# A change to a kernel

A Trainium2 kernel in Tile. Each change is traced through the code before it is run; then its result is given, and at the end why.

## The inputs

From the reference program:

~~~python
D_MODEL = 2048
BATCH = 1
SEQ = 256
DEPTH = 1
HEAD_DIM = 128
GRID_W = 64
Q_BLOCK = 128
A_Q_HEADS = 8
A_KV_HEADS = 2
A_GROUP = A_Q_HEADS // A_KV_HEADS
B_HEADS = 8
WIN_ROWS_MAX = 8
WIN_COLS = 16
A_WIDTH = A_Q_HEADS * HEAD_DIM
B_WIDTH = B_HEADS * HEAD_DIM
MIX_WIDTH = A_WIDTH + B_WIDTH
A_KV_WIDTH = A_KV_HEADS * HEAD_DIM
IN_WIDTH = A_WIDTH + 2 * A_KV_WIDTH + 3 * B_WIDTH
D_FF = 4 * D_MODEL
PLE_DIM = 256
ROPE_THETA = 10000.0
ROPE_AXIS_DIM = HEAD_DIM // 2
NORM_EPS = 1e-6
CTX_LEN = 256
D_CONV = D_MODEL // 2
CONV_WIDTH = 31
CONV_PAD = (CONV_WIDTH - 1) // 2
D_HGRN = D_MODEL // 2
HGRN_HEAD_DIM = 128
HGRN_HEADS = D_HGRN // HGRN_HEAD_DIM
HGRN_CHUNK = 64
D_FF_2 = 4 * D_MODEL
N_MOD = 6
EPS = 1e-6
D_IN = 5 * D_HGRN + 2 * D_CONV + 2 * D_MODEL
_drawn_inputs = setup_inputs
def setup_inputs(seed=0):
    out = dict(first_inputs(seed))
    for name, value in second_inputs(seed + 1).items():
        if name != "x":
            out[name + "_2"] = value
    return out
def setup_inputs(seed=0):
    import zlib
    import numpy as np
    out = dict(_drawn_inputs(seed))
    spreads = {}
    factors = {'q_norm': 3.73,
     'k_norm': 3.203,
     'pre_ple_norm': 5.635,
     'ctx_2': 8.0,
     'c_ctx_2': 8.0,
     'b_mod_2': 3.637,
     'norm_pre_mix_2': 5.952,
     'norm_post_mix_2': 7.9,
     'norm_pre_mlp_2': 6.643,
     'norm_post_mlp_2': 7.849,
     'conv_dw_b_2': 64.0,
     'conv_ln_g_2': 64.0,
     'conv_ln_b_2': 200.0,
     'hgrn_lb_logits_2': 8.0,
     'hgrn_norm_g_2': 8.0}
    for name, (base, spread) in spreads.items():
        noise = np.random.default_rng([zlib.crc32(name.encode()), seed]).standard_normal(out[name].shape)
        drawn = base * np.exp(spread * noise) if base else spread * noise
        out[name] = __import__('jax').numpy.asarray(drawn.astype(out[name].dtype))
    for name, factor in factors.items():
        out[name] = (out[name] * factor).astype(out[name].dtype)
    return out
~~~

## The kernel

This version passes the check below. Parts that the changes do not touch are left out, as marked.

~~~python
import math
from collections import deque
from contextlib import ExitStack
import numpy as np
import concourse.bacc as bacc
import concourse.bass as bass
import concourse.tile as tile
from concourse import bass_utils, mybir
from concourse._compat import with_exitstack
F32 = mybir.dt.float32
F32R = mybir.dt.float32r
U8 = mybir.dt.uint8
AF = mybir.ActivationFunctionType
ALU = mybir.AluOpType
AX = mybir.AxisListType
P = 128
T = 256
D = 2048
KT = D // P
FF = 8192
NB = 512
HD = 128
EPS = 1e-6
SCALE = 1.0 / math.sqrt(HD)
NEG = -1.0e30
GRID_W = 64
CONV_W = 31
LOOK_DMA = 6
LOOK_SPLIT = 3
CREDIT = 1.4
VEC_A = 16
VEC_M = 102
VEC_C = 14
COLS = {}
def _col_layout():
    off = 0
    for name, n in (
        ("pre_mix_norm", 16), ("pre_mlp_norm", 16), ("pre_ple_norm", 16),
        ("norm_pre_mix_2", 16), ("norm_pre_mlp_2", 16), ("norm_post_mix_2", 16), ("norm_post_mlp_2", 16), ("c_2", 16), ("c_ctx_2", 16),
        ("b_mod_2", 96), ("conv_dw_b_2", 8), ("conv_ln_g_2", 8), ("conv_ln_b_2", 8),
        ("hgrn_norm_g_2", 8), ("hgrn_lb_logits_2", 32), ("conv_dw_w_2", 8 * CONV_W),
    ):
        COLS[name] = (off, n)
        off += n
    return off
NCOLS = _col_layout()
class Lhs:
    def __init__(self):
        self.parts, self.ready = {}, set()
    def put(self, k0, hi, lo):
        for i in range(hi.shape[1]):
            self.parts[k0 + i] = (hi[:, i], lo[:, i])
    def __getitem__(self, kt):
        return self.parts[kt]
class Unit:
    def __init__(self, mode, w, lhs, evac=None, kts=None, first=True, last=True, ps=None, pre=None,
                 half=None, tail=False):
        self.mode, self.w, self.lhs, self.evac = mode, w, lhs, evac
        self.kts = list(kts) if kts is not None else list(range(w.shape[0] // P))
        self.first, self.last, self.pre, self.half, self.tail = first, last, pre, half, tail
        self.ps = ps if ps is not None else {}
@with_exitstack
def tile_two_blocks(ctx: ExitStack, tc: tile.TileContext, a: dict):
    nc = tc.nc
    PS = bass.MemoryType.PSUM
    pool = lambda n, b, **kw: ctx.enter_context(tc.tile_pool(name=n, bufs=b, **kw))
    cp = pool("cp", 1)
    big = pool("big", 6)
    mid = pool("mid", 2)
# ... lines 70 to 79 left out
    ctx.enter_context(tc.manual_schedule())
    act, dve, pool_e, pe = nc.scalar, nc.vector, nc.gpsimd, nc.tensor
    cnt = [0]
    def nm(s):
        cnt[0] += 1
        return f"{s}_{cnt[0]}"
    def slot(dt=F32):
        return big.tile([P, 4096], dt, tag="big", name=nm("big"))
    def slot8(dt=F32):
        return mid.tile([P, 2048], dt, tag="mid", name=nm("mid"))
    def t4(dt=F32):
        return tmp.tile([P, 1024], dt, tag="tmp", name=nm("tmp"))
    def t2():
        return t2p.tile([P, 512], F32, tag="t2", name=nm("t2"))
    def st(n):
        return stp.tile([P, 16], F32, tag="st", name=nm("st"))[:, 0:n]
    def bank():
        return msp.tile([P, 512], F32, tag="ms", name=nm("ms"))
    def lhs16(lhs):
        h, l = slot(F32R), slot(F32R)
        lhs.put(0, h.rearrange("p (k t) -> p k t", t=T), l.rearrange("p (k t) -> p k t", t=T))
        return lhs
    def lhs_pair(lhs, k0, t):
        s = t.rearrange("p (a k t) -> p a k t", a=2, t=T)
        lhs.put(k0, s[:, 0], s[:, 1])
        return s[:, 0], s[:, 1]
    def stt(out, in0, scalar, in1, op0=ALU.mult, op1=ALU.add):
        dve.scalar_tensor_tensor(out, in0, scalar, in1, op0=op0, op1=op1)
    def tt(out, in0, in1, op):
        dve.tensor_tensor(out=out, in0=in0, in1=in1, op=op)
    def ts(out, in0, s1, s2=None, op0=ALU.mult, op1=None):
        if op1 is None:
            dve.tensor_scalar(out, in0, s1, None, op0=op0)
        else:
            dve.tensor_scalar(out, in0, s1, s2, op0=op0, op1=op1)
    def actf(out, in_, func, **kw):
        act.activation(out=out, in_=in_, func=func, **kw)
    def f32(ap):
        return ap.bitcast(F32)
    cols = cp.tile([P, NCOLS], F32, name="cols")
    ident = cp.tile([P, P], F32, name="ident")
    ones = cp.tile([P, P], F32, name="ones")
    hmask = cp.tile([P, 14, 64], U8, name="hmask")
    nhalf = cp.tile([P, 1], F32, name="nhalf")
    modc = cp.tile([P, 128], F32, name="modc")
    silc = cp.tile([P, 32], F32, name="silc")
    lbt = cp.tile([P, 32], F32, name="lbt")
    sblk = cp.tile([P, 64], F32, name="sblk")
    def col(name, i=None):
        o, n = COLS[name]
        return cols[:, o:o + n] if i is None else cols[:, o + i:o + i + 1]
    lanes = {"a": deque(), "b": deque(), "c": deque()}
    credit = [0.0]
    def run_lane(k):
        q = lanes[k]
        if not q:
            return False
        try:
            credit[0] -= next(q[0]) or 0.0
        except StopIteration:
            q.popleft()
            return run_lane(k)
        return True
    def tick():
        credit[0] = max(min(credit[0] + CREDIT, CREDIT), -1.5)
        run_lane("a")
        for k in ("c", "b"):
            if credit[0] > 0:
                run_lane(k)
        n = 3 if len(vops) > 6 else 2
        while vops and n and (credit[0] > 0 or len(vops) > 4):
            vops.popleft()()
            credit[0] -= 0.67
            n -= 1
    def flush(ks="acb"):
        while any(run_lane(k) for k in ks):
            pass
    def need(lhs, kt):
        while kt not in lhs.ready:
            assert any(run_lane(k) for k in "acb"), "operand never made"
    def rms_pow(out, ss, n):
        tmpv = st(out.shape[1])
        ts(tmpv, ss, 1.0 / n, EPS, ALU.mult, ALU.add)
        pool_e.tensor_tensor(out=out, in0=tmpv, in1=nhalf.to_broadcast([P, out.shape[1]]), op=ALU.pow)
    def split_into(lhs, kt, src):
        hi, lo = lhs[kt]
        actf(hi, src, AF.Copy)
        tt(lo, src, f32(hi), ALU.subtract)
    def tr_block(src, b, lhs, s1, b1=None):
        for pr in range(2):
            pb = bank().rearrange("p (j t) -> p j t", j=2)
            for j in range(2):
                kt = 4 * b + 2 * pr + j
                for h in range(2):
                    pe.transpose(pb[:, j, h * P:(h + 1) * P], src[:, h, kt * P:(kt + 1) * P], ident)
            for j in range(2):
                kt = 4 * b + 2 * pr + j
                hi, lo = lhs[kt]
                if b1 is None:
                    actf(hi, pb[:, j], AF.Copy, scale=s1[:, kt:kt + 1])
                    stt(lo, pb[:, j], s1[:, kt:kt + 1], f32(hi), ALU.mult, ALU.subtract)
                else:
                    actf(hi, pb[:, j], AF.Identity, scale=s1[:, kt:kt + 1], bias=b1[:, kt:kt + 1])
                    y = t2()[:, 0:T]
                    if j == 0:
                        ts(y, pb[:, j], s1[:, kt:kt + 1], b1[:, kt:kt + 1], ALU.mult, ALU.add)
                    else:
                        actf(y, pb[:, j], AF.Identity, scale=s1[:, kt:kt + 1], bias=b1[:, kt:kt + 1])
                    tt(lo, y, f32(hi), ALU.subtract)
                lhs.ready.add(kt)
    nsl = lambda w, c0: w[:, c0:c0 + NB]
    subs = []
    def add(u):
        for i in range(0, len(u.kts), 2):
            subs.append((u, i, min(2, len(u.kts) - i)))
    raws, his, los = {}, {}, {}
    def emit_dma(i):
        u, k0, n = subs[i]
        raw = rawp.tile([P, 2, NB], F32, tag="raw", name=nm("raw"))
        r0 = u.kts[k0] * P
        nc.sync.dma_start(out=raw[:, 0:n], in_=u.w[r0:r0 + n * P, :].rearrange("(k p) n -> p k n", p=P))
        raws[i] = raw
    def emit_split(i):
        u, k0, n = subs[i]
        raw = raws.pop(i)
        hi = hip.tile([P, 2, NB], F32R, tag="whi", name=nm("whi"))
        lo = lop.tile([P, 2, NB], F32R, tag="wlo", name=nm("wlo"))
        actf(hi[:, 0:n], raw[:, 0:n], AF.Copy)
        tt(lo[:, 0:n], raw[:, 0:n], f32(hi[:, 0:n]), ALU.subtract)
        his[i], los[i] = hi, lo
    def emit_vec(i):
        u, k0, n = subs[i]
        u.evac(u, raws.pop(i), k0, n)
    def emit_mm(i):
        u, k0, n = subs[i]
        if k0 == 0:
            if u.pre is not None:
                u.pre()
            if u.first:
                u.ps["t"] = accp.tile([P, 1024], F32, tag="acc", name=nm("acc"))
        ps = u.ps["t"]
        held.append((his.pop(i), los.pop(i), [u.kts[k0 + j] for j in range(n)]))
        done = k0 + n == len(u.kts)
        tail = u.tail and k0 + 4 >= len(u.kts)
        if u.mode == "nat":
            for s in range(2):
                if s == 0:
                    nat_mm(u, ps, held[-1:], s)
                elif not tail:
                    nat_mm(u, ps, held, s)
                elif done:
                    u.half(ps, 0)
                    nat_mm(u, ps, held, s)
        else:
            hi, lo, kts = held[0]
            for j, kt in enumerate(kts):
                need(u.lhs, kt)
                xh, xl = u.lhs[kt]
                first, last = u.first and kt == u.kts[0], u.last and kt == u.kts[-1]
                for b in range(4):
                    o = ps[:, b * T:(b + 1) * T]
                    sl = slice(b * P, (b + 1) * P)
                    pe.matmul(o, lhsT=hi[:, j, sl], rhs=xh, start=first and b % 2 == 0, stop=False)
                    pe.matmul(o, lhsT=hi[:, j, sl], rhs=xl, start=False, stop=False)
                    pe.matmul(o, lhsT=lo[:, j, sl], rhs=xh, start=False, stop=last and b % 2 == 1)
        if not tail or done:
            held.clear()
        if done:
            credit[0] -= 1.2
            if u.half is not None:
                if not tail:
                    u.half(ps, 0)
                u.half(ps, 1)
            elif u.evac is not None:
                u.evac(ps)
    held = []
    def nat_mm(u, ps, parts, s):
        o = ps[:, s * NB:(s + 1) * NB]
        sl = slice(s * P, (s + 1) * P)
        for hi, lo, kts in parts:
            for j, kt in enumerate(kts):
                need(u.lhs, kt)
                xh, xl = u.lhs[kt]
                first, last = u.first and kt == u.kts[0], u.last and kt == u.kts[-1]
                pe.matmul(o, lhsT=xh[:, sl], rhs=hi[:, j], start=first, stop=False)
                pe.matmul(o, lhsT=xh[:, sl], rhs=lo[:, j], start=False, stop=False)
                pe.matmul(o, lhsT=xl[:, sl], rhs=hi[:, j], start=False, stop=last)
    rows = lambda ap: ap.rearrange("(s p) d -> p s d", p=P)
    H = {"x": slot().rearrange("p (s d) -> p s d", s=2), "dram": a["x"][0]}
    h, xin = H["x"], rows(a["x"][0])
    def spill():
        H["dram"] = drp.tile([T, D], F32, name=nm("xs"))
        pool_e.dma_start(out=rows(H["dram"]), in_=H["x"])
    def reload():
        H["x"] = slot().rearrange("p (s d) -> p s d", s=2)
        pool_e.dma_start(out=H["x"], in_=rows(H["dram"]))
    nc.sync.dma_start(out=ident, in_=a["ident"])
    nc.scalar.dma_start(out=cols, in_=a["cols"])
    def load_x(b):
        nc.sync.dma_start(out=h[:, :, b * NB:(b + 1) * NB], in_=xin[:, :, b * NB:(b + 1) * NB])
    dve.memset(ones, 1.0)
    dve.memset(nhalf, -0.5)
    lhs_in = lhs16(Lhs())
    def rowtile(dst, src, n):
        pool_e.dma_start(out=dst, in_=src.rearrange("(o n) -> o n", o=1).to_broadcast([P, n]))
    rstd0 = cp.tile([P, 2], F32, name="rstd0")
    rstd1 = cp.tile([P, 2], F32, name="rstd1")
    att = slot()
    qaT = att[:, 0:2048].rearrange("p (h t) -> p h t", h=8)
    kaT = att[:, 2048:2560].rearrange("p (h t) -> p h t", h=2)
    va = att[:, 2560:3072].rearrange("p (s c) -> p s c", s=2)
    tabs = att[:, 3072:4096].rearrange("p (k s d) -> p k s d", k=4, s=2)
    def start_task():
        ss = st(8)
        for b in range(4):
            tr_block(h, b, lhs_in, col("pre_mix_norm"))
            yield 0.0
        for b in range(4):
            for s in range(2):
                actf(t2(), h[:, s, b * NB:(b + 1) * NB], AF.Square, accum_out=ss[:, s * 4 + b:s * 4 + b + 1])
            if b == 1:
                yield 0.0
        s2 = st(2)
        dve.tensor_reduce(out=s2, in_=ss.rearrange("p (s b) -> p s b", s=2), axis=AX.X, op=ALU.add)
        rms_pow(rstd0, s2, D)
        yield 0.0
    def prep_task():
        for _ in range(8):
            yield 0.0
        silu_c()
        yield 0.1
        lg = col("hgrn_lb_logits_2").rearrange("p (d l h) -> p d l h", d=2, l=2)
        mx, e0, e1 = st(16), st(16), st(16)
        v = lambda x: x.rearrange("p (d h) -> p d h", d=2)
        tt(v(mx), lg[:, :, 0], lg[:, :, 1], ALU.max)
        tt(v(e0), lg[:, :, 0], v(mx), ALU.subtract)
        tt(v(e1), lg[:, :, 1], v(mx), ALU.subtract)
        actf(e0, e0, AF.Exp)
        actf(e1, e1, AF.Exp)
        tt(e1, e1, e0, ALU.add)
        dve.reciprocal(out=e1, in_=e1)
        tt(lbt[:, 0:16], e0, e1, ALU.mult)
        ts(lbt[:, 16:32], lbt[:, 0:16], -1.0, 1.0, ALU.mult, ALU.add)
        yield 0.6
        hm = t4()[:, 0:896].rearrange("p (l t) -> p l t", l=14)
        pool_e.dma_start(out=hm, in_=a["hmask"])
        for _ in range(4):
            yield 0.0
        dve.tensor_copy(hmask, hm)
        yield 1.0
        cs = t2().rearrange("p (k s d) -> p k s d", k=2, s=2)
        pool_e.dma_start(out=cs, in_=a["rope"])
        gq = t2()
        pool_e.dma_start(out=gq, in_=a["qkn"].rearrange("(o k) d -> o (k d)", o=1).to_broadcast([P, 512]))
        gq = gq.rearrange("p (k o d) -> p k o d", k=4, o=1)
        for _ in range(4):
            yield 0.0
        for k in range(4):
            tt(tabs[:, k], cs[:, k % 2], gq[:, k].to_broadcast([P, 2, HD]), ALU.mult)
        S["tabs"] = True
        yield 1.5
    lanes["a"].append(start_task())
    lanes["b"].append(prep_task())
    mixT = lhs16(Lhs())
    def ev_scaled(dst, ps, rstd):
        for s in range(2):
            actf(dst[:, s], ps[:, s * NB:(s + 1) * NB], AF.Copy, scale=rstd[:, s:s + 1])
    def norm_rope_task(nat, c0, nh, tab, dstT, key):
        x = nat[:, :, c0:c0 + nh * HD].rearrange("p s (h d) -> p s h d", d=HD)
        rot = t4().rearrange("p (s c) -> p s c", s=2)[:, :, 0:nh * HD].rearrange("p s (h d) -> p s h d", d=HD)
        tt(rot, x, x, ALU.mult)
        ss, rs = st(2 * nh), st(2 * nh)
        dve.tensor_reduce(out=ss.rearrange("p (s h) -> p s h", s=2), in_=rot, axis=AX.X, op=ALU.add)
        rms_pow(rs, ss, HD)
        yield 2.4
        rsb = rs.rearrange("p (s h o) -> p s h o", s=2, o=1)
        while "tabs" not in S:
            yield 0.0
        for s in range(2):
            tt(x[:, s], x[:, s], rsb[:, s].to_broadcast([P, nh, HD]), ALU.mult)
        yield 1.2
        cg, sg = tabs[:, tab], tabs[:, tab + 1]
        for s in range(2):
            xv = x[:, s].rearrange("p h (r i d) -> p h r i d", r=2, i=2)
            rv = rot[:, s].rearrange("p h (r i d) -> p h r i d", r=2, i=2)
            sv = sg[:, s].rearrange("p (o r i d) -> p o r i d", o=1, r=2, i=2)
            for i in range(2):
                tt(rv[:, :, :, i], xv[:, :, :, 1 - i], sv[:, :, :, i].to_broadcast([P, nh, 2, 32]), ALU.mult)
        yield 1.4
        for s in range(2):
            tt(x[:, s], x[:, s], cg[:, s:s + 1].to_broadcast([P, nh, HD]), ALU.mult)
            tt(x[:, s], x[:, s], rot[:, s], ALU.add)
        yield 2.4
        yield from tr_heads(nat, c0, nh, dstT, key)
    def tr_heads(nat, c0, nh, dstT, key):
        yield 0.0
        for p0 in range(0, nh, 2):
            pb = bank().rearrange("p (j t) -> p j t", j=2)
            for j in range(2):
                for s in range(2):
                    c = c0 + (p0 + j) * HD
                    pe.transpose(pb[:, j, s * P:(s + 1) * P], nat[:, s, c:c + HD], ident)
            actf(dstT[:, p0:p0 + 2], pb, AF.Copy)
            if p0 + 2 >= nh:
                S[key] = True
            yield 0.0
    def heads_task(hs, keys):
        n = len(hs)
        pt, ptT = {}, {}
        while any(k not in S for k in keys):
            yield 0.0
        for i in range(n + 2):
            if i >= 2:
                kt, _, _, v, _ = hs[i - 2]
                po = bank()[:, 0:T]
                w = ptT.pop(i - 2)
                for ks in range(2):
                    pe.matmul(po, lhsT=v[:, ks], rhs=w[:, ks], start=ks == 0, stop=ks == 1)
                split_into(mixT, kt, po)
                mixT.ready.add(kt)
            if 1 <= i <= n:
                w = pt.pop(i - 1)
                pb = bank().rearrange("p (k t) -> p k t", k=2)
                for ks in range(2):
                    for s in range(2):
                        pe.transpose(pb[:, ks, s * P:(s + 1) * P], w[:, s, ks * P:(ks + 1) * P], ident)
                wT = t2().rearrange("p (k t) -> p k t", k=2)
                actf(wT, pb, AF.Copy)
                ptT[i - 1] = wT
            if i < n:
                kt, qT, kT, v, bias = hs[i]
                pb = bank().rearrange("p (s k) -> p s k", s=2)
                for s in range(2):
                    pe.matmul(pb[:, s], lhsT=qT[:, s * P:(s + 1) * P], rhs=kT, start=True, stop=True)
                w = t2().rearrange("p (s k) -> p s k", s=2)
                src, sc = pb, SCALE
                if bias is not None:
                    row = lambda z: z.rearrange("p s (r c) -> p (s r) c", c=GRID_W)
                    stt(row(w), row(pb), SCALE, row(bias)[:, :, ::-1], ALU.mult, ALU.add)
                    src, sc = w, 1.0
                mx, sm = st(2), st(2)
                dve.tensor_reduce(out=mx, in_=src, axis=AX.X, op=ALU.max)
                ts(mx, mx, -sc)
                for s in range(2):
                    actf(w[:, s], src[:, s], AF.Exp, scale=sc, bias=mx[:, s:s + 1], accum_out=sm[:, s:s + 1])
                dve.reciprocal(out=sm, in_=sm)
                for s in range(2):
                    ts(w[:, s], w[:, s], sm[:, s:s + 1])
                pt[i] = w
            yield 1.5 if bias is None else 2.1
        S["heads", hs[0][0]] = True
    nats = {}
    def ev_qa(u):
        def f(ps):
            nat = t4().rearrange("p (s c) -> p s c", s=2)
            ev_scaled(nat, ps, rstd0)
            lanes["c"].append(norm_rope_task(nat, 0, 4, 0, qaT[:, 4 * u:4 * u + 4], ("q", u)))
        return f
    def ev_kva(ps):
        nat = t4().rearrange("p (s c) -> p s c", s=2)
        ev_scaled(nat, ps, rstd0)
        dve.tensor_copy(va, nat[:, :, 256:512])
        lanes["c"].append(norm_rope_task(nat, 0, 2, 2, kaT, "ka"))
        lanes["b"].append(heads_task([(i, qaT[:, i], kaT[:, i // 4], va[:, :, (i // 4) * HD:(i // 4 + 1) * HD], None)
                                      for i in range(8)], [("q", 0), ("q", 1), "ka"]))
    grp = {}
    def ev_b(g, which):
        def f(ps):
            if which == 0:
                while g == 1 and ("heads", 0) not in S:
                    assert run_lane("c") or run_lane("b")
                s = slot()
                grp[g] = dict(q=s[:, 0:1024].rearrange("p (h t) -> p h t", h=4),
                              k=s[:, 1024:2048].rearrange("p (h t) -> p h t", h=4),
                              v=s[:, 2048:3072].rearrange("p (s c) -> p s c", s=2),
                              m=s[:, 3072:3584].rearrange("p (s k) -> p s k", s=2))
                b8 = slot8()
                grp[g]["b"] = b8.rearrange("p (h s k) -> p h s k", h=4, s=2)
                t = a["bias_flip"]
                bv = b8.rearrange("p (h s r c) -> p h s r c", h=4, s=2, r=4)
                for hh in range(4):
                    for s in range(2):
                        for rl in range(2):
                            src = bass.AP(t.tensor, t.offset + (4 * g + hh) * 465 + (7 - 2 * s - rl) * 31 + 15 - 63,
                                          [[1, 64], [31, 4], [1, 64]])
                            pool_e.dma_start(out=bv[rl * 64:rl * 64 + 64, hh, s], in_=src)
                pool_e.dma_start(out=grp[g]["m"], in_=a["wmask"])
            gd = grp[g]
            if which == 2:
                ev_scaled(gd["v"], ps, rstd0)
                for hh in range(4):
                    tt(gd["b"][:, hh], gd["b"][:, hh], gd["m"], ALU.add)
                lanes["b"].append(heads_task([(8 + 4 * g + i, gd["q"][:, i], gd["k"][:, i],
                                               gd["v"][:, :, i * HD:(i + 1) * HD], gd["b"][:, i]) for i in range(4)],
                                             [(g, 0), (g, 1)]))
                return
            nat = t4().rearrange("p (s c) -> p s c", s=2)
            ev_scaled(nat, ps, rstd0)
            lanes["c"].append(tr_heads(nat, 0, 4, gd["q" if which == 0 else "k"], (g, which)))
        return f
    w_o = a["w_o"][0]
    S = {}
    def new_mix():
        S["mix"] = slot().rearrange("p (s d) -> p s d", s=2)
        S["ss"] = st(8)
    def sq_gain(nb, s, src, after):
        actf(t2(), src, AF.Square, accum_out=S["ss"][:, s * 4 + nb:s * 4 + nb + 1])
        tt(S["blk"][nb][:, s], src, S["gain", nb], ALU.mult)
        if after is not None:
            after(s)
    def set_blocks(mix, last=None):
        S["blk"] = [mix[:, :, nb * NB:(nb + 1) * NB] for nb in range(4)]
        if last is not None:
            S["blk"][3] = last
    def ev_mix(nb, after=None):
        def f(ps, s):
            if nb == 0 and s == 0:
                new_mix()
                set_blocks(S["mix"])
            sq_gain(nb, s, ps[:, s * NB:(s + 1) * NB], after)
        return f
    def resid_rs(s, scale=None):
        s1, rs = st(1), st(1)
        dve.tensor_reduce(out=s1, in_=S["ss"][:, s * 4:s * 4 + 4], axis=AX.X, op=ALU.add)
        if scale is not None:
            q = st(1)
            tt(q, scale[:, s:s + 1], scale[:, s:s + 1], ALU.mult)
            tt(s1, s1, q, ALU.mult)
            tt(s1, s1, q, ALU.mult)
        rms_pow(rs, s1, D)
        if scale is not None:
            tt(rs, rs, q, ALU.mult)
        return rs
    def upd(rs, b, s, dst=None):
        x = H["x"][:, s, b * NB:(b + 1) * NB]
        stt(x if dst is None else dst, S["blk"][b][:, s], rs, x, ALU.mult, ALU.add)
    def after_resid(lhs, gcol, rstd_out, scale=None):
        def f(s):
            rs = resid_rs(s, scale)
            if s == 0:
                for b in range(4):
                    upd(rs, b, s)
            else:
                lhs16(lhs)
                upd(rs, 0, s)
                upd(rs, 1, s)
                lanes["a"].append(task(rs))
        def task(rs):
# ... lines 528 to 530 left out
            for b in range(4):
                tr_block(x, b, lhs, gcol)
                if b < 2:
                    upd(rs, b + 2, 1)
# ... lines 535 to 541 left out
        return f
    def after_mod(lhs, sc0, sh0, dst, gname, ahead=None, lane="a"):
        ss, rs2 = st(8), st(2)
        def sums(s, b):
            sl = slice(b * NB, (b + 1) * NB)
            actf(t2(), H["x"][:, s, sl], AF.Square, accum_out=ss[:, s * 4 + b:s * 4 + b + 1])
        def rstd(s):
            s1 = st(1)
            dve.tensor_reduce(out=s1, in_=ss[:, s * 4:s * 4 + 4], axis=AX.X, op=ALU.add)
            rms_pow(rs2[:, s:s + 1], s1, D)
        def scale(s, b):
            sl = slice(b * NB, (b + 1) * NB)
            ts(S["mix"][:, s, sl], H["x"][:, s, sl], rs2[:, s:s + 1])
        def f(s):
            if s == 0 and ahead is not None:
                ahead()
            rs = resid_rs(s)
            if s == 0:
                for b in range(4):
                    upd(rs, b, s)
            else:
                lhs16(lhs)
                lanes[lane].append(task(rs))
        def task(rs):
# ... lines 566 to 574 left out
            for b in range(4):
                scale(0, b)
            rstd(1)
            scale(1, 0)
            yield 2.2
            for b in range(4):
                if b < 3:
                    scale(1, b + 1)
                tr_block(S["mix"], b, lhs, dst, modc[:, sh0:sh0 + 16])
                yield 2.4
            spill()
            yield 0.0
        return f
    def load_row(src, nb):
        t = t2()
        rowtile(t, src[nb * NB:(nb + 1) * NB], NB)
        S["gain", nb] = t
    u_lhs = Lhs()
    psA, psB = {}, {}
    def mlp(w_up, w_dn, lhs, pre_last, after):
        chunks = {}
        dl = [Lhs() for _ in range(4)]
        def ev_up(c, u):
            def f(ps):
                if u == 0:
                    chunks[c] = lhs_pair(dl[c // 2], 8 * (c % 2), slot(F32R))
                hi, lo = (z[:, 4 * u:4 * u + 4] for z in chunks[c])
                r = t4()
                actf(r, ps, AF.Relu)
                actf(r, r, AF.Square)
                rv = r.rearrange("p (k t) -> p k t", t=T)
                actf(hi, rv, AF.Copy)
                tt(lo, rv, f32(hi), ALU.subtract)
                k0 = 8 * (c % 2) + 4 * u
                dl[c // 2].ready.update(range(k0, k0 + 4))
            return f
        def ev_dn(d, nb):
            def f(ps):
                if d == 0 and nb == 0:
                    new_mix()
                pv = ps.rearrange("p (s c) -> p s c", s=2)
                dst = S["mix"][:, :, nb * NB:(nb + 1) * NB]
                if d == 0:
                    actf(dst, pv, AF.Copy)
                else:
                    tt(dst, dst, pv, ALU.add)
            return f
        def ev_last(nb):
            def f(ps, s):
                if nb == 3 and s == 0:
                    set_blocks(S["mix"], t4().rearrange("p (s c) -> p s c", s=2))
                elif nb == 0 and s == 0:
                    set_blocks(S["mix"])
                dst = S["mix"][:, s, nb * NB:(nb + 1) * NB]
                tt(dst, dst, ps[:, s * NB:(s + 1) * NB], ALU.add)
                sq_gain(nb, s, dst, after if nb == 3 else None)
            return f
        def up(c):
            return [Unit("T", nsl(w_up, c * 1024 + u * NB), lhs, ev_up(c, u))
                    for u in range(2)]
        def down(d):
            wd = w_dn[d * 2048:(d + 1) * 2048, :]
            if d < 3:
                return [Unit("nat", nsl(wd, nb * NB), dl[d], ev_dn(d, nb)) for nb in range(4)]
            return [Unit("nat", nsl(wd, nb * NB), dl[d], pre=pre_last(nb), half=ev_last(nb), tail=nb == 3)
                    for nb in range(4)]
# ... lines 641 to 644 left out
    def ev_vec(blk, with_ctx, st_):
        def f(u, raw, k0, n):
            def op(j, kt, c):
                def g():
                    if kt == 0 and c == 0:
                        st_["acc"] = vap.tile([P, 1024], F32, tag="vacc", name=nm("vacc")).rearrange(
                            "p (c n) -> p c n", c=2)
                    acc = st_["acc"][:, c]
                    sc = silc[:, c * 16 + kt:c * 16 + kt + 1]
                    if kt == 0:
                        ts(acc, raw[:, j], sc)
                    else:
                        stt(acc, raw[:, j], sc, acc, ALU.mult, ALU.add)
                    if kt == 15 and c == int(with_ctx):
                        lanes["a"].append(finish_vec(blk, with_ctx, st_["acc"]))
# ... lines 660 to 667 left out
        for _ in range(3):
            yield 0.0
        pb = bank()
# ... lines 671 to 681 left out
    def gate_row_task(c0, nb):
        dg = t2()
        for j in range(4):
            ts(dg[:, j * P:(j + 1) * P], ident, modc[:, c0 + nb * 4 + j:c0 + nb * 4 + j + 1])
        S["gain", nb] = t2()
        yield 0.5
        yield 0.0
        pb = bank()
        for j in range(4):
            pe.matmul(pb[:, j * P:(j + 1) * P], lhsT=ones, rhs=dg[:, j * P:(j + 1) * P], start=True, stop=True)
        actf(S["gain", nb], pb, AF.Copy)
        yield 0.0
# ... lines 694 to 700 left out
    def add_mixed(units, n):
        steps = [(u, i, min(2, len(u.kts) - i)) for u in units for i in range(0, len(u.kts), 2)]
        done = 0
        for k, step in enumerate(steps):
            subs.append(step)
            while done < n * (k + 1) // len(steps):
                subs.append(vec_all.pop(0))
                done += 1
    def silu_c():
        cc = cols[:, COLS["c_2"][0]:COLS["c_2"][0] + 32]
        actf(silc, cc, AF.Sigmoid)
        tt(silc, silc, cc, ALU.mult)
# ... lines 713 to 731 left out
    rstd2 = cp.tile([P, 2], F32, name="rstd2")
    def before_ple(nb):
        def f():
            load_row(a["post_mlp_norm"][0], nb)
            if nb == 0:
                reload()
                lanes["b"].append(p_task())
        return f
    def before_gate(nb):
        def f():
            load_row(a["post_ple_norm"][0], nb)
            if nb == 0:
                lanes["b"].append(ctx_task())
        return f
# ... lines 746 to 752 left out
    E = {}
    def p_task():
        pn = t2().rearrange("p (s c) -> p s c", s=2)
        pool_e.dma_start(out=pn, in_=a["p"][0, 0].rearrange("(s p) c -> p s c", p=P))
        for _ in range(5):
# ... lines 758 to 760 left out
        pb = bank().rearrange("p (k t) -> p k t", k=2)
# ... lines 762 to 767 left out
    def ev_proj(nb):
        def f(ps):
            if nb == 0:
                E["e"] = slot().rearrange("p (s d) -> p s d", s=2)
            actf(E["e"][:, :, nb * NB:(nb + 1) * NB], ps.rearrange("p (s c) -> p s c", s=2), AF.Copy)
        return f
# ... lines 774 to 799 left out
    def mk_scale(dst, sc0, gname):
        stt(dst, modc[:, sc0:sc0 + 16], 1.0, col(gname), ALU.add, ALU.mult)
    def norm_mod_task(src, xn, lhs, s1, b1):
        ss, rs = st(8), st(2)
        for b in range(4):
# ... lines 805 to 817 left out
        for _ in range(3):
# ... lines 819 to 822 left out
    def ctx_task():
        cn = slot().rearrange("p (s d) -> p s d", s=2)
        pool_e.dma_start(out=cn, in_=a["ctx_2"][0].rearrange("(s p) d -> p s d", p=P))
        mk_scale(s_m, 16, "norm_pre_mix_2")
        mk_scale(s_c, 48, "norm_pre_mix_2")
        for _ in range(14):
            yield 0.0
        lhs16(c_lhs)
        yield from norm_mod_task(cn, cn, c_lhs, s_c, modc[:, 32:48])
        reload()
        S["ctx"] = True
    w2 = a["w_in_2"][0]
    S0 = {}
    C = {}
    def lb_col(d, hd):
        return lbt[:, d * 8 + hd:d * 8 + hd + 1], lbt[:, 16 + d * 8 + hd:16 + d * 8 + hd + 1]
    def forget(f, ps, d, g):
        actf(f, ps, AF.Sigmoid)
        for i in range(4):
            lb, omlb = lb_col(d, 4 * g + i)
            fi = f[:, i * T:(i + 1) * T]
            ts(fi, fi, omlb, lb, ALU.mult, ALU.add)
    def ctx_state_task(g, d, f):
        f3 = f.rearrange("p (h t) -> p h t", t=T)
        pr = t4()
# ... lines 848 to 867 left out
        pb = bank()
# ... lines 869 to 877 left out
    def ev_ctx(g, which):
        def f(ps):
            if which == 0:
                C[g] = t4().rearrange("p (s c) -> p s c", s=2)
                actf(C[g], ps.rearrange("p (s c) -> p s c", s=2), AF.Copy)
                return
            ft = t4()
            forget(ft, ps, which - 1, g)
            lanes["b"].append(ctx_state_task(g, which - 1, ft))
        return f
    ctx_units = [Unit("nat" if k == 0 else "T", nsl(w2, 1024 * k + NB * g), c_lhs, ev_ctx(g, k))
                 for g in range(2) for k in range(3)]
    def ctx_first():
        while "ctx" not in S:
            assert run_lane("b")
# ... lines 893 to 895 left out
    V = {}
    def cwt(b, j):
        o = COLS["conv_dw_w_2"][0] + b * CONV_W + j
        return cols[:, o:o + 1]
    def ev_cg(g):
        def f(ps):
            V["sig"] = t4()
            actf(V["sig"], ps, AF.Sigmoid)
        return f
# ... lines 905 to 919 left out
    def conv_h_task():
        co, pad = V["co"], V["pad"]
        for j in range(CONV_W):
            for b in range(4):
                o = co[:, b].rearrange("p (r c) -> p r c", c=64)
                src = pad[:, b, :, j:j + 64]
                if j == 0:
                    ts(o, src, cwt(b, j), col("conv_dw_b_2", b), ALU.mult, ALU.add)
                else:
                    stt(o, src, cwt(b, j), o, ALU.mult, ALU.add)
            yield 1.6
# ... lines 931 to 967 left out
        pr = bank()[:, 0:T]
# ... lines 969 to 989 left out
    R = {}
# ... lines 991 to 1011 left out
    def hgrn_task(g):
# ... lines 1013 to 1045 left out
        while m < 128:
            nb_ = 64 // m
            pss = []
            for d in range(2):
                pb = bank()
                pbv = pb.rearrange("p (s h t) -> p s h t", s=2, h=4)
                K_, Q_ = (Kf, Qf) if d == 0 else (Kb, Qb)
                for s in range(2):
                    for i in range(4):
                        sl = slice(s * P, (s + 1) * P)
                        rhs = Q_[:, i, sl].rearrange("p (j o m) -> p j o m", o=2, m=m)[:, :, 1 - d]
                        pe.matmul(pbv[:, s, i].rearrange("p (j m) -> p j m", m=m), lhsT=K_[:, i, sl], rhs=rhs,
                                  start=True, stop=True)
                pss.append(pb)
            yield 0.0
# ... lines 1061 to 1082 left out
        for d in range(2):
            pb = bank().rearrange("p (h t) -> p h t", h=4)
            K_, Q_ = (Kf, Qf) if d == 0 else (Kb, Qb)
            ss_, tt_ = (slice(0, P), slice(P, T)) if d == 0 else (slice(P, T), slice(0, P))
            for i in range(4):
                pe.matmul(pb[:, i], lhsT=K_[:, i, ss_], rhs=Q_[:, i, tt_], start=True, stop=True)
            actf(xx[:, d], pb, AF.Copy)
        yield 0.0
        tt(Qf[:, :, P:T], Qf[:, :, P:T], cur[:, 0:4, 0:1].to_broadcast([P, 4, P]), ALU.mult)
# ... lines 1092 to 1094 left out
        for s in range(2):
            po = bank().rearrange("p (h c) -> p h c", h=4)
            for i in range(4):
                hh = 4 * g + i
                vs = slice(i * P, (i + 1) * P)
                sl = slice(s * P, (s + 1) * P)
                pe.matmul(po[:, i], lhsT=sc[:, s, i], rhs=v[:, s, vs], start=True, stop=False)
                pe.matmul(po[:, i], lhsT=xx[:, 1 - s, i], rhs=v[:, 1 - s, vs], start=False, stop=False)
                pe.matmul(po[:, i], lhsT=Qf[:, i, sl], rhs=s0[:, 0, hh], start=False, stop=False)
                pe.matmul(po[:, i], lhsT=Qb[:, i, sl], rhs=s0[:, 1, hh], start=False, stop=True)
            yield 0.0
            ss, rs = st(4), st(4)
            jk = t2().rearrange("p (h c) -> p h c", h=4)
            for i in range(4):
                actf(jk[:, i], po[:, i], AF.Square, accum_out=ss[:, i:i + 1])
            rms_pow(rs, ss, HD)
            for i in range(4):
                stt(on[s][:, i], po[:, i], rs[:, i:i + 1], r["g"][:, s, i], ALU.mult, ALU.mult)
            yield 1.0
        hh, hl = lhs_pair(hg_T, 4 * g, slot8(F32R))
        for s in range(2):
            pb = bank().rearrange("p (h t) -> p h t", h=4)
            for i in range(4):
                pe.transpose(pb[:, i], on[s][:, i], ident)
            for i in range(4):
                kt = 4 * g + i
                gc = col("hgrn_norm_g_2", kt)
                hi, lo = (z[:, i, s * P:(s + 1) * P] for z in (hh, hl))
                actf(hi, pb[:, i], AF.Copy, scale=gc)
                stt(lo, pb[:, i], gc, f32(hi), ALU.mult, ALU.subtract)
                if s == 1:
                    hg_T.ready.add(kt)
            yield 1.0
    col0 = dict(i=0, f=1024, b=2048, q=3072, g=4096)
    b2 = []
    def hg_units(g):
        return [Unit("nat" if k in "ig" else "T", nsl(w2, col0[k] + NB * g), x_lhs, ev_hg(g, k)) for k in "ifbgq"]
    def conv_units(g):
        return [Unit("T", nsl(w2, 6144 + NB * g), x_lhs, ev_cg(g)), Unit("T", nsl(w2, 5120 + NB * g), x_lhs, ev_cv(g))]
    b2 += conv_units(0) + conv_units(1) + hg_units(0) + hg_units(1)
    y_T = Lhs()
    M = {}
    def ev_sig(ps):
        M["sig"] = t4()
        actf(M["sig"], ps, AF.Sigmoid)
    def ev_pw(nb):
        def f(ps):
            if nb == 0:
                M["y"] = slot().rearrange("p (n c) -> p n c", n=4)
            tt(M["y"][:, nb], M["sig"], ps, ALU.mult)
        return f
    def ev_ho(nb):
        def f(ps):
            if nb == 0:
                M["T"] = [slot(F32R).rearrange("p (k t) -> p k t", t=T) for _ in range(2)]
                y_T.put(0, *M["T"])
            y = M["y"][:, nb]
            tt(M["sig"], M["sig"], ps, ALU.mult)
            tt(y, y, M["sig"], ALU.add)
            yv = y.rearrange("p (k t) -> p k t", t=T)
            hi, lo = (z[:, 4 * nb:4 * nb + 4] for z in M["T"])
            actf(hi, yv, AF.Copy)
            tt(lo, yv, f32(hi), ALU.subtract)
            y_T.ready.update(range(4 * nb, 4 * nb + 4))
        return f
    for nb in range(4):
# ... lines 1161 to 1168 left out
    def pre_out(nb):
        def f():
            lanes["a"].append(gate_row_task(96, nb))
            if nb == 0:
                reload()
        return f
    out_units = [Unit("nat", nsl(w_out, nb * NB), y_T, half=ev_mix(nb, after_wout if nb == 3 else None), tail=nb == 3,
                      pre=pre_out(nb)) for nb in range(4)]
    for u in b2[:14]:
        add(u)
    add_mixed(b2[14:], len(vec_all) - 32)
    for u in out_units:
        add(u)
    def pre_last2(nb):
        def f():
            lanes["a"].append(gate_row_task(112, nb))
            if nb == 0:
                reload()
        return f
    def after_mlp2(s):
        rs = resid_rs(s)
        ov = rows(a["out"][0])
        for b in range(4):
            sl = slice(b * NB, (b + 1) * NB)
            upd(rs, b, s, S["mix"][:, s, sl])
            if b % 2 == 1:
                sl = slice((b - 1) * NB, (b + 1) * NB)
                (nc.sync if b == 1 else nc.scalar).dma_start(out=ov[:, s, sl], in_=S["mix"][:, s, sl])
    mlp2 = mlp(a["mlp_w1_2"][0], a["mlp_w2_2"][0], m_lhs, pre_last2, after_mlp2)
    add_mixed(mlp2[:-8], 32)
    for u in mlp2[-8:]:
        add(u)
    prods = [i for i, sub in enumerate(subs) if sub[0].mode != "vec"]
    loaded = taken = 0
    def load_ahead():
        nonlocal loaded
        while loaded < min(taken + LOOK_DMA, len(subs)):
            if loaded < 8 and loaded % 2 == 0:
                load_x(loaded // 2)
            emit_dma(loaded)
            loaded += 1
    def take(end):
        nonlocal taken
        while taken <= end:
            (emit_vec if subs[taken][0].mode == "vec" else emit_split)(taken)
            taken += 1
            load_ahead()
    load_ahead()
    for k, i in enumerate(prods):
        if k == 0:
            run_lane("a")
            take(prods[0])
            run_lane("a")
        u = subs[i][0]
        if k and subs[prods[k - 1]][0].tail and not subs[prods[k - 1]][0] is u:
            need(u.lhs, u.kts[0])
        look = LOOK_SPLIT - int(u.tail and subs[i][1] + subs[i][2] == len(u.kts))
        take(prods[min(k + min(look, k + 1), len(prods) - 1)])
        emit_mm(i)
        tick()
    take(len(subs) - 1)
    flush()
def _consts():
    n_freq = 32
    t = np.arange(T)
    freqs = (np.float32(10000.0) ** (-np.arange(n_freq, dtype=np.float32) / np.float32(n_freq))).astype(np.float32)
    tab = np.zeros((P, 2, 2, HD), np.float32)
    for rc, pos in enumerate((t // GRID_W, t % GRID_W)):
        ang = (pos.astype(np.float32)[:, None] * freqs[None, :]).astype(np.float32)
        c = np.cos(ang.astype(np.float64)).astype(np.float32).reshape(2, P, n_freq).transpose(1, 0, 2)
        s = np.sin(ang.astype(np.float64)).astype(np.float32).reshape(2, P, n_freq).transpose(1, 0, 2)
        o = rc * 64
        tab[:, 0, :, o:o + 32] = c
        tab[:, 0, :, o + 32:o + 64] = c
        tab[:, 1, :, o:o + 32] = -s
        tab[:, 1, :, o + 32:o + 64] = s
    col = t % GRID_W
    c0 = np.clip(col - 8, 0, GRID_W - 16)
    inside = (col[None, :] >= c0[:, None]) & (col[None, :] < c0[:, None] + 16)
    inside = inside.reshape(T, 4, GRID_W)[:, :, ::-1].reshape(T, T)
    wmask = np.where(inside, np.float32(0.0), np.float32(NEG)).astype(np.float32)
    wmask = np.ascontiguousarray(wmask.reshape(2, P, T).transpose(1, 0, 2))
    hm = np.zeros((P, 14, 64), np.float32)
    s = np.arange(P)
    for lev in range(7):
# ... lines 1254 to 1257 left out
        hm[:, 2 * lev + 1] = (s[:, None] // m) == (2 * j + 1)[None, :]
    return dict(rope=tab, wmask=wmask, hmask=hm, ident=np.eye(P, dtype=np.float32))
_DIRECT = (
    "x", "p", "w_in", "w_o", "post_mix_norm", "w_up", "w_down", "post_mlp_norm", "w_ple_gate",
# ... lines 1262 to 1264 left out
def _layout(inputs):
    arrs = {n: np.ascontiguousarray(np.asarray(inputs[n])) for n in _DIRECT}
    parts = []
    for name in COLS:
# ... lines 1269 to 1273 left out
        parts.append(v)
    arrs["cols"] = np.ascontiguousarray(np.concatenate(parts, axis=1))
    q, k = np.asarray(inputs["q_norm"])[0], np.asarray(inputs["k_norm"])[0]
    sw = lambda v: v.reshape(2, 2, 32)[:, ::-1].reshape(HD)
# ... lines 1278 to 1281 left out
def build(nc, arrs):
    aps = {}
    for n, v in arrs.items():
        aps[n] = nc.dram_tensor(n, v.shape, mybir.dt.from_np(v.dtype), kind="ExternalInput").ap()
    aps["out"] = nc.dram_tensor("out", (1, T, D), F32, kind="ExternalOutput").ap()
    with tile.TileContext(nc) as tc:
        tile_two_blocks(tc, aps)
def kernel(**inputs):
    arrs = _layout(inputs)
    nc = bacc.Bacc("TRN2", target_bir_lowering=False, num_devices=1)
    build(nc, arrs)
    res = bass_utils.run_bass_kernel_spmd(nc, [arrs], core_ids=[0])
    return res.results[0]["out"]
~~~

## The check

Each version is built for the chip and then run in the instruction-level simulator with its race detector on. The run must end, and the outputs must be finite and agree with the reference within bounds. A version can fail by a data race, a semaphore race, a deadlock, NaN or inf, wrong values, a read of memory that it has not written, or a refusal by the build. The simulator fills memory that was never written with NaN and refuses most reads of bytes that still belong to an earlier tile. Tile gives a tile its slot at its first write; tiles of one tag take their slots in the order in which the code first writes them, while other ready work may be reordered; a deadlock over slots is found when the kernel is built. The race detector takes semaphore waits and drains, with what follows from them, as order. Queue order serves between TensorE's matmuls and transposes, except in the row-tile case below; on another engine it does not order a compute instruction's write after an earlier compute instruction's read, whatever the distance. It also counts as data races, when nothing orders them, two engines on one PSUM bank and 32-partition quadrant, reads included; two matmuls from different row tiles of one tiling mode into one bank and quadrant; and two Pool instructions in which different Q7 cores both read or both write the same 16 partitions, the cores being counted from each operand's start partition. A wait on an engine's compute instruction covers its earlier compute instructions. Most reads of SBUF or PSUM bytes last written under another tensor's name are refused, padding included.

## Change 1, to the kernel above

~~~diff
--- before.py
+++ after.py
@@ -28,6 +28,8 @@
 LOOK_DMA = 6
 LOOK_SPLIT = 3
 CREDIT = 1.4
+TAIL = 3
+WARM = 6
 VEC_A = 16
 VEC_M = 102
 VEC_C = 14
@@ -120,6 +122,7 @@
     ident = cp.tile([P, P], F32, name="ident")
     ones = cp.tile([P, P], F32, name="ones")
     hmask = cp.tile([P, 14, 64], U8, name="hmask")
+    gain0 = cp.tile([P, 16], F32, name="gain0")
     nhalf = cp.tile([P, 1], F32, name="nhalf")
     modc = cp.tile([P, 128], F32, name="modc")
     silc = cp.tile([P, 32], F32, name="silc")
@@ -166,27 +169,29 @@
         actf(hi, src, AF.Copy)
         tt(lo, src, f32(hi), ALU.subtract)
     def tr_block(src, b, lhs, s1, b1=None):
-        for pr in range(2):
-            pb = bank().rearrange("p (j t) -> p j t", j=2)
-            for j in range(2):
-                kt = 4 * b + 2 * pr + j
-                for h in range(2):
-                    pe.transpose(pb[:, j, h * P:(h + 1) * P], src[:, h, kt * P:(kt + 1) * P], ident)
-            for j in range(2):
-                kt = 4 * b + 2 * pr + j
-                hi, lo = lhs[kt]
-                if b1 is None:
-                    actf(hi, pb[:, j], AF.Copy, scale=s1[:, kt:kt + 1])
-                    stt(lo, pb[:, j], s1[:, kt:kt + 1], f32(hi), ALU.mult, ALU.subtract)
+        for pr in range(2 * b, 2 * b + 2):
+            tr_pair(src, pr, lhs, s1, b1)
+    def tr_pair(src, pr, lhs, s1, b1=None):
+        pb = bank().rearrange("p (j t) -> p j t", j=2)
+        for j in range(2):
+            kt = 2 * pr + j
+            for h in range(2):
+                pe.transpose(pb[:, j, h * P:(h + 1) * P], src[:, h, kt * P:(kt + 1) * P], ident)
+        for j in range(2):
+            kt = 2 * pr + j
+            hi, lo = lhs[kt]
+            if b1 is None:
+                actf(hi, pb[:, j], AF.Copy, scale=s1[:, kt:kt + 1])
+                stt(lo, pb[:, j], s1[:, kt:kt + 1], f32(hi), ALU.mult, ALU.subtract)
+            else:
+                actf(hi, pb[:, j], AF.Identity, scale=s1[:, kt:kt + 1], bias=b1[:, kt:kt + 1])
+                y = t2()[:, 0:T]
+                if j == 0:
+                    ts(y, pb[:, j], s1[:, kt:kt + 1], b1[:, kt:kt + 1], ALU.mult, ALU.add)
                 else:
-                    actf(hi, pb[:, j], AF.Identity, scale=s1[:, kt:kt + 1], bias=b1[:, kt:kt + 1])
-                    y = t2()[:, 0:T]
-                    if j == 0:
-                        ts(y, pb[:, j], s1[:, kt:kt + 1], b1[:, kt:kt + 1], ALU.mult, ALU.add)
-                    else:
-                        actf(y, pb[:, j], AF.Identity, scale=s1[:, kt:kt + 1], bias=b1[:, kt:kt + 1])
-                    tt(lo, y, f32(hi), ALU.subtract)
-                lhs.ready.add(kt)
+                    actf(y, pb[:, j], AF.Identity, scale=s1[:, kt:kt + 1], bias=b1[:, kt:kt + 1])
+                tt(lo, y, f32(hi), ALU.subtract)
+            lhs.ready.add(kt)
     nsl = lambda w, c0: w[:, c0:c0 + NB]
     subs = []
     def add(u):
@@ -220,7 +225,7 @@
         ps = u.ps["t"]
         held.append((his.pop(i), los.pop(i), [u.kts[k0 + j] for j in range(n)]))
         done = k0 + n == len(u.kts)
-        tail = u.tail and k0 + 4 >= len(u.kts)
+        tail = u.tail and k0 + 2 * TAIL >= len(u.kts)
         if u.mode == "nat":
             for s in range(2):
                 if s == 0:
@@ -273,11 +278,15 @@
     def reload():
         H["x"] = slot().rearrange("p (s d) -> p s d", s=2)
         pool_e.dma_start(out=H["x"], in_=rows(H["dram"]))
-    nc.sync.dma_start(out=ident, in_=a["ident"])
-    nc.scalar.dma_start(out=cols, in_=a["cols"])
     def load_x(b):
-        nc.sync.dma_start(out=h[:, :, b * NB:(b + 1) * NB], in_=xin[:, :, b * NB:(b + 1) * NB])
+        sl = slice(b * T, (b + 1) * T)
+        nc.sync.dma_start(out=h[:, :, sl], in_=xin[:, :, sl])
+    nc.scalar.dma_start(out=ident, in_=a["ident"])
+    nc.scalar.dma_start(out=gain0, in_=a["cols"][:, 0:16])
     dve.memset(ones, 1.0)
+    warm = bank()
+    for i in range(WARM):
+        pe.matmul(warm[:, 0:P], lhsT=ones, rhs=ones, start=True, stop=True)
     dve.memset(nhalf, -0.5)
     lhs_in = lhs16(Lhs())
     def rowtile(dst, src, n):
@@ -291,20 +300,21 @@
     tabs = att[:, 3072:4096].rearrange("p (k s d) -> p k s d", k=4, s=2)
     def start_task():
         ss = st(8)
-        for b in range(4):
-            tr_block(h, b, lhs_in, col("pre_mix_norm"))
+        for pr in range(8):
+            tr_pair(h, pr, lhs_in, gain0)
+            if pr == 3:
+                nc.scalar.dma_start(out=cols, in_=a["cols"])
             yield 0.0
         for b in range(4):
             for s in range(2):
                 actf(t2(), h[:, s, b * NB:(b + 1) * NB], AF.Square, accum_out=ss[:, s * 4 + b:s * 4 + b + 1])
-            if b == 1:
-                yield 0.0
+            yield 0.0
         s2 = st(2)
         dve.tensor_reduce(out=s2, in_=ss.rearrange("p (s b) -> p s b", s=2), axis=AX.X, op=ALU.add)
         rms_pow(rstd0, s2, D)
         yield 0.0
     def prep_task():
-        for _ in range(8):
+        for _ in range(14):
             yield 0.0
         silu_c()
         yield 0.1
@@ -462,8 +472,8 @@
                         for rl in range(2):
                             src = bass.AP(t.tensor, t.offset + (4 * g + hh) * 465 + (7 - 2 * s - rl) * 31 + 15 - 63,
                                           [[1, 64], [31, 4], [1, 64]])
-                            pool_e.dma_start(out=bv[rl * 64:rl * 64 + 64, hh, s], in_=src)
-                pool_e.dma_start(out=grp[g]["m"], in_=a["wmask"])
+                            nc.sync.dma_start(out=bv[rl * 64:rl * 64 + 64, hh, s], in_=src)
+                nc.sync.dma_start(out=grp[g]["m"], in_=a["wmask"])
             gd = grp[g]
             if which == 2:
                 ev_scaled(gd["v"], ps, rstd0)
@@ -1203,8 +1213,8 @@
     def load_ahead():
         nonlocal loaded
         while loaded < min(taken + LOOK_DMA, len(subs)):
-            if loaded < 8 and loaded % 2 == 0:
-                load_x(loaded // 2)
+            if loaded < 8:
+                load_x(loaded)
             emit_dma(loaded)
             loaded += 1
     def take(end):
@@ -1222,7 +1232,9 @@
         u = subs[i][0]
         if k and subs[prods[k - 1]][0].tail and not subs[prods[k - 1]][0] is u:
             need(u.lhs, u.kts[0])
-        look = LOOK_SPLIT - int(u.tail and subs[i][1] + subs[i][2] == len(u.kts))
+        look = LOOK_SPLIT
+        if u.tail:
+            look -= max(0, TAIL - (len(u.kts) - subs[i][1]) // 2)
         take(prods[min(k + min(look, k + 1), len(prods) - 1)])
         emit_mm(i)
         tick()
~~~

### Trace

1. The hunks in order.
 - Constants `TAIL = 3`, `WARM = 6`.
 - New `gain0` [P,16] F32 in `cp`.
 - `tr_block` is split into `tr_pair`, with the same `bank()` and `t2()` calls.
 - The tail window in `emit_mm` widens, touching `held`, `whi` and `wlo`.
 - `load_x` moves 256 columns instead of 512. `ident` and `gain0` are loaded on the scalar queue, and the `cols` load moves into `start_task`.
 - Six warm matmuls go into one `ms` bank.
 - `start_task` has eight pair steps, then four square steps, then the `rstd0` step.
 - `prep_task` idles 14 steps instead of 8.
 - The bias and mask loads in `ev_b` move from `pool_e` to `nc.sync`.
 - `load_ahead` calls `load_x` for each of loads 0 to 7.
 - `look` gets a new formula.

2. Does `tr_pair` keep the index mapping? Block b calls pr = 2b and 2b+1, and kt = 2·pr + j. For b=3 this gives kt 12 to 15, as the old 4b + 2pr + j did. The bank is [P,512], with 256 columns per j. The mapping is unchanged.

3. `gain0` is filled from `a["cols"][:, 0:16]`. `_col_layout` places `pre_mix_norm` at offset 0 with 16 columns, so the values match. The DMA is traced before the first `tr_pair`. `ident` is likewise written before any transpose. As an SBUF scale and scalar operand `gain0` is legal.

4. Warm matmuls: `dve.memset(ones, 1.0)` precedes them in the code, so Tile places a wait. The output is 128 fp32 columns of one bank, every write has `start=True`, and only TensorE writes it with one full row tile. Queue order serves there. The bank is never read, and its release follows the sixth matmul. That closes.

5. Tail and `held`. The number of `kts` is 16.
 - With k0=10, 10+6 >= 16, so the tail covers k0 = 10, 12, 14.
 - k0=10: `TAIL - 6//2` = 0, look 3. `held` has 1 entry, plus 3 ahead, so 4 live pairs.
 - k0=12: 3-2 = 1, look 2. `held` has 2, plus 2, so 4.
 - k0=14: 3-1 = 2, look 1. `held` has 3, plus 1, so 4.
 - Old values: an ordinary step had 1+3 and the old last step had 2+2, also 4.

 Peak use of `whi` and `wlo` is unchanged. At `done`, `u.half(ps, 0)` reads columns 0:512, which is one bank, while `nat_mm(..., 1)` writes the other bank. No collision follows.

6. x loads: load i brings columns 256i to 256i+255 for i = 0 to 7. `tr_pair` pr reads exactly those. The initial `load_ahead()` traces loads 0 to 5. After `take(prods[0])`, load 6 is traced. At k=0, look is min(3,1) = 1, so `take` reaches sub 1 and load 7 follows. Pair 7 is the eighth lane step, at the tick of k=5. The writes come first in the code.

7. Is `cols` read before its new DMA? It is issued in lane "a" step 4, which is the tick of k=1. The visible early reader is `silu_c()` in `prep_task`, the 15th step of lane "b". Lane "b" gets at most one step per tick, and `need` picks "a" first. The DMA is traced well before that. `silc` is now written later. Which subs carry the first vec work is in unprinted lines, so that order cannot be settled.

8. `ev_b` DMAs on sync: each is a plain F32 copy with no cast or accumulate, legal on HWDGE. The destination slots come from `slot()` and `slot8()`, and the waits on their release refer to instructions already written. For g==1 the loop on `("heads", 0)` still runs first. No cycle appears in the printed lines.

9. When is `rstd0` first written, and who reads it? In `start_task`, steps 1 to 8 are pairs 0 to 7. Steps 9 to 12 are the squares for b = 0, 1, 2, 3, each followed by its own `yield 0.0`. Step 13 does `tensor_reduce` and `rms_pow(rstd0, s2, D)`. In the old code, steps 1 to 4 were blocks, step 5 took b = 0, 1, and step 6 wrote `rstd0`.

10. Count of lane "a" steps. At k==0 the loop calls `run_lane("a")` twice: steps 1 and 2. Each `tick()` adds one. Does `need` add any? `emit_mm(k)` for a first unit over kt 0 to 15 wants kt 2k and 2k+1, which is pair k. Before it, 2+k steps have run, so pair k is ready and `need` returns at once.
 - Before `emit_mm(0)`: 2 steps, pairs 0 and 1.
 - Before `emit_mm(3)`: 5 steps.
 - Before `emit_mm(7)`: 9 steps, so only the first squares are traced.

11. `emit_mm(7)` has k0=14, n=2, `done` true, and calls `u.evac(ps)`. Every printed evacuation for `lhs_in` products uses the statistic: `ev_qa` and `ev_kva` call `ev_scaled(nat, ps, rstd0)`, and `ev_b` does the same for each `which` (directly to `gd["v"]` for 2). `ev_scaled` gives `rstd[:, s:s + 1]` as the ScalarE scale. The write in step 13 comes at the tick of k=10, three products later. In the old code step 6 came at the tick of k=3, before k=7. Tile derives order from code order, so the read precedes the only write of `rstd0` and nothing makes it wait.

12. Could the first unit finish later? The list of input units is not printed. `Unit` allows partial `kts` with shared `ps`. If two halves of two units were interleaved, the first evacuation would be at `emit_mm(11)`, with exactly 13 steps run, and `rstd0` would be written. Against that, `load_x` is paced at one pair per sub over the first eight subs, which matches one unit walking kt 0 to 15 in order. That remains the one escape.

13. Weighing. Steps 2 to 6 close. Steps 7 and 8 close as far as the lines show. The gap of step 11 is certain on every schedule when the first unit is a whole one, and it is met at the first evacuation. The forecast is a read of `rstd0` bytes that nothing has written, with NaN only as its consequence.

Verdict before the run: it reads memory that it has not written, or goes out of bounds (chance of passing: 35 in 100).

### Result

The version read memory that it had not written, or went out of bounds.

~~~text
RuntimeError: Attempt to read data for sbuf tensor rstd0_119 (id: 19) accessed memory that's uninitialized
~~~

## Trying a fix

Step 11 of the trace found this fault: `rstd0_119` is the tile `rstd0`, read by `ev_scaled` before its only write in step 13 of `start_task`. A repair must force that write before the first evacuation. `silu_c()` moved later as well, so reads of `silc` get the same guard.

~~~diff
--- before.py
+++ after.py
@@ -313,4 +313,5 @@
         dve.tensor_reduce(out=s2, in_=ss.rearrange("p (s b) -> p s b", s=2), axis=AX.X, op=ALU.add)
         rms_pow(rstd0, s2, D)
+        S["rstd0"] = True
         yield 0.0
     def prep_task():
@@ -318,4 +319,5 @@
             yield 0.0
         silu_c()
+        S["silc"] = True
         yield 0.1
         lg = col("hgrn_lb_logits_2").rearrange("p (d l h) -> p d l h", d=2, l=2)
@@ -353,4 +355,6 @@
     mixT = lhs16(Lhs())
     def ev_scaled(dst, ps, rstd):
+        while "rstd0" not in S:
+            assert run_lane("a")
         for s in range(2):
             actf(dst[:, s], ps[:, s * NB:(s + 1) * NB], AF.Copy, scale=rstd[:, s:s + 1])
@@ -661,4 +665,6 @@
                             "p (c n) -> p c n", c=2)
                     acc = st_["acc"][:, c]
+                    while "silc" not in S:
+                        assert run_lane("b")
                     sc = silc[:, c * 16 + kt:c * 16 + kt + 1]
                     if kt == 0:
~~~

`ev_scaled` now runs lane "a" until `rms_pow(rstd0, s2, D)` has been written, so Tile places the read after it, whatever the unit order. The forced steps take only `t2` and `st` tiles, and every x load precedes them. The `silc` guard is idle if its writer already ran. The remaining risk is the 14 idle steps of `prep_task`: `tabs` comes later, so `t4` tiles live longer and the unprinted buffer counts may run short. Chance of passing: 77 in 100.

The patched version passed the check.

The run confirms that with the patch every read of `rstd0` follows its write; the patched version was not run on a chip. It cures the fault and keeps the finer steps, but a first whole unit traces the last four of them together inside its evacuation. Every printed read of `rstd0` goes through `ev_scaled`, and the pass with a guard there bears that reader out; which unit reached it first rests on the left-out unit list. The `silc` guard was not tested alone and may be idle. The worry over `t4` buffers did not come true. Squaring earlier blocks inside the pair steps of `start_task` is another place to mend.

## Why change 1 failed

The rule comes from the code and the message: a read traced before the only write has nothing to wait for. Before the change, pacing alone protected these lines: the write was step 6, at the tick of k=3, ahead of a first evacuation at k=7.

A chip would be harmed (not run): ScalarE would scale the projection by whatever those bytes held.

The trace in hindsight. The forecast was right. Step 11 decided it, on the counts of steps 9 and 10. The tail arithmetic of step 5 also recounts to 4 live pairs at k0 = 10, 12 and 14.

Steps 11 and 12 rested on the unprinted list of input units. The result shows that some read of `rstd0` came before its write, which leaves no room for the escape of step 12. Step 7 left the vec work open and step 8 could judge only printed lines. The patched version keeps the late `cols` load, the 14 idle steps and the sync-queue bias loads, so none of them fails this check. It also adds a guard on `silc`, so its pass does not show that the vec work of step 7 was safe without one.

To carry over. When a change splits a generator that is stepped once per product into more yields, recount the step that makes each shared value against the first product whose evacuation reads it, and look for a readiness test at that reader.
